# Moving the transposes of the gate weights and history rows from behind input block 7 to the middle of block 6 of the mixer

A Trainium2 kernel in raw Bass, reviewed for correctness before it was run.

## The reference

~~~python
import jax, jax.numpy as jnp
from jax import lax
import numpy as np
D_MODEL = 1024
BATCH = 1
SEQ = 256
DEPTH = 1
DEC_BATCH = 8
DEC_SEQ = 1
PAST_LEN = 2048
PAGE_SIZE = 128
N_BRANCH = 4
BR_WIDTH = D_MODEL // 2
N_GROUPS = 4
GROUP_CH = BR_WIDTH // N_GROUPS
CHUNK = 128
CONV_B_WIDTH = 3
POOL_WINDOWS = (2, 4, 8, 16)
POOL_STATE = max(POOL_WINDOWS) - 1
CONF_WIDTH = 31
N_EXPERTS = 64
TOP_K = 8
N_EXPERT_GROUPS = 8
TOPK_GROUPS = 4
D_EXPERT = D_MODEL // 4
D_SHARED = D_EXPERT
ROUTED_SCALE = 2.5
EPS = 1e-6
A_COLS = 2 * BR_WIDTH
B_COLS = 3 * BR_WIDTH
C_COLS = BR_WIDTH
D_COLS = 2 * BR_WIDTH
G_COLS = N_BRANCH * D_MODEL
IN_COLS = A_COLS + B_COLS + C_COLS + D_COLS + G_COLS
IN_SPLITS = (A_COLS, A_COLS + B_COLS, A_COLS + B_COLS + C_COLS, A_COLS + B_COLS + C_COLS + D_COLS)
kernel_name = "hybrid_gated_conv_pool_chunkmlp_moe_decoder_step"
def rmsnorm(x, g):
    x32 = x.astype(jnp.float32)
    y = x32 * lax.rsqrt(jnp.mean(x32 * x32, axis=-1, keepdims=True) + EPS)
    return (y * g.astype(jnp.float32)).astype(x.dtype)
def layernorm(x, g, b):
    x32 = x.astype(jnp.float32)
    mu = jnp.mean(x32, axis=-1, keepdims=True)
    xc = x32 - mu
    var = jnp.mean(xc * xc, axis=-1, keepdims=True)
    return (xc * lax.rsqrt(var + EPS) * g.astype(jnp.float32) + b.astype(jnp.float32)).astype(x.dtype)
def causal_depthwise_conv(x, prev, w):
    xp = jnp.concatenate([prev.astype(x.dtype), x], axis=1)
    y = lax.conv_general_dilated(xp, w[:, None, :].astype(x.dtype), (1,), 'VALID',
                                 dimension_numbers=('NWC', 'WIO', 'NWC'),
                                 feature_group_count=x.shape[-1])
    return y, xp[:, -(w.shape[0] - 1):]
def chunk_spatial_gate(v, w_s, b_s):
    bsz, t, c = v.shape
    n_chunks = -(-t // CHUNK)
    pad = n_chunks * CHUNK - t
    vp = jnp.pad(v, ((0, 0), (0, pad), (0, 0))).reshape(bsz, n_chunks, CHUNK, N_GROUPS, GROUP_CH)
    mask = jnp.tril(jnp.ones((CHUNK, CHUNK), dtype=bool))
    w = jnp.where(mask[None], w_s, 0).astype(v.dtype)
    s = jnp.einsum('gpq,bnqgc->bnpgc', w, vp) + jnp.transpose(b_s)[None, None, :, :, None].astype(v.dtype)
    return s.reshape(bsz, n_chunks * CHUNK, c)[:, :t]
def multi_scale_pool(p, prev, start_pos):
    bsz, t, c = p.shape
    xp = jnp.concatenate([prev.astype(p.dtype), p], axis=1)
    cs = jnp.pad(jnp.cumsum(xp.astype(jnp.float32), axis=1), ((0, 0), (1, 0), (0, 0)))
    end = cs[:, POOL_STATE + 1:]
    pos = start_pos + jnp.arange(t)
    outs = []
    for g, win in enumerate(POOL_WINDOWS):
        sl = slice(g * GROUP_CH, (g + 1) * GROUP_CH)
        s0 = POOL_STATE + 1 - win
        wsum = end[:, :, sl] - cs[:, s0:s0 + t, sl]
        cnt = jnp.minimum(win, pos + 1).astype(jnp.float32)[None, :, None]
        outs.append(wsum / cnt)
    mean = jnp.concatenate(outs, axis=-1)
    return (mean - p.astype(jnp.float32)).astype(p.dtype), xp[:, -POOL_STATE:]
def token_mixer(h, conv_prev, pool_prev, conf_prev, start_pos, w_in, sgu_ln_g, sgu_ln_b, sgu_w, sgu_b,
                conv_w, pool_w, pool_scale, conf_w, conf_b, conf_ln_g, conf_ln_b, w_branch, w_out):
    bsz, t, _ = h.shape
    z = h @ w_in
    za, zb, zc, zd, zg = jnp.split(z, IN_SPLITS, axis=-1)
    u, v = jnp.split(jax.nn.gelu(za, approximate=False), 2, axis=-1)
    v = layernorm(v, sgu_ln_g, sgu_ln_b)
    ya = u * chunk_spatial_gate(v, sgu_w, sgu_b)
    gate_b, gate_c, hb = jnp.split(zb, 3, axis=-1)
    conv_out, conv_state = causal_depthwise_conv(gate_c * hb, conv_prev, conv_w)
    yb = gate_b * conv_out
    pooled, pool_state = multi_scale_pool(zc, pool_prev, start_pos)
    yc = jnp.einsum('btgc,gcd->btgd', pooled.reshape(bsz, t, N_GROUPS, GROUP_CH), pool_w)
    yc = yc.reshape(bsz, t, BR_WIDTH) * pool_scale
    a, b = jnp.split(zd, 2, axis=-1)
    glu = a * jax.nn.sigmoid(b)
    dconv, conf_state = causal_depthwise_conv(glu, conf_prev, conf_w)
    yd = jax.nn.silu(layernorm(dconv + conf_b, conf_ln_g, conf_ln_b))
    branches = jnp.stack([ya, yb, yc, yd], axis=2)
    proj = jnp.einsum('btkc,kcd->btkd', branches, w_branch)
    gates = jax.nn.sigmoid(zg.reshape(bsz, t, N_BRANCH, D_MODEL))
    merged = jnp.sum(gates * proj, axis=2)
    return merged @ w_out, (conv_state, pool_state, conf_state, v)
def moe_ffn(h, router_w, router_bias, e_gate, e_up, e_down, s_gate, s_up, s_down):
    n = h.shape[0]
    scores = jax.nn.sigmoid((h @ router_w).astype(jnp.float32))
    biased = scores + router_bias.astype(jnp.float32)
    grp = biased.reshape(n, N_EXPERT_GROUPS, N_EXPERTS // N_EXPERT_GROUPS)
    grp_score = jnp.sum(lax.top_k(grp, 2)[0], axis=-1)
    _, grp_idx = lax.top_k(grp_score, TOPK_GROUPS)
    grp_mask = jnp.sum(jax.nn.one_hot(grp_idx, N_EXPERT_GROUPS, dtype=jnp.float32), axis=1) > 0
    expert_mask = jnp.repeat(grp_mask, N_EXPERTS // N_EXPERT_GROUPS, axis=1)
    _, idx = lax.top_k(jnp.where(expert_mask, biased, -jnp.inf), TOP_K)
    w = jnp.take_along_axis(scores, idx, axis=1)
    w = w / jnp.sum(w, axis=-1, keepdims=True) * ROUTED_SCALE
    gates = jnp.zeros((n, N_EXPERTS), jnp.float32).at[jnp.arange(n)[:, None], idx].set(w)
    hg = jnp.einsum('nd,edf->nef', h, e_gate)
    hu = jnp.einsum('nd,edf->nef', h, e_up)
    act = jax.nn.silu(hg) * hu * gates[:, :, None].astype(h.dtype)
    routed = jnp.einsum('nef,efd->nd', act, e_down)
    shared = (jax.nn.silu(h @ s_gate) * (h @ s_up)) @ s_down
    return routed + shared
def decoder_layer(x, c, conv_prev, pool_prev, conf_prev, start_pos, per_sequence_moe,
                  ada_w, ada_b, norm1_g, norm2_g, w_in, sgu_ln_g, sgu_ln_b, sgu_w, sgu_b,
                  conv_w, pool_w, pool_scale, conf_w, conf_b, conf_ln_g, conf_ln_b,
                  w_branch, w_out, router_w, router_bias, e_gate, e_up, e_down,
                  s_gate, s_up, s_down):
    mod = (jax.nn.silu(c) @ ada_w + ada_b)[:, None, :]
    shift1, scale1, gate1, shift2, scale2, gate2 = jnp.split(mod, 6, axis=-1)
    h = rmsnorm(x, norm1_g) * (1 + scale1) + shift1
    mix, new_states = token_mixer(h, conv_prev, pool_prev, conf_prev, start_pos, w_in, sgu_ln_g, sgu_ln_b,
                                  sgu_w, sgu_b, conv_w, pool_w, pool_scale, conf_w, conf_b,
                                  conf_ln_g, conf_ln_b, w_branch, w_out)
    x = x + gate1 * mix
    h = rmsnorm(x, norm2_g) * (1 + scale2) + shift2
    moe = lambda tok: moe_ffn(tok, router_w, router_bias, e_gate, e_up, e_down, s_gate, s_up, s_down)
    if per_sequence_moe:
        f = lax.map(moe, h)
    else:
        f = moe(h.reshape(-1, D_MODEL)).reshape(h.shape)
    x = x + gate2 * f
    return x, new_states
def setup_inputs(seed: int = 0) -> dict:
    key = jax.random.key(seed)
    ks = iter(jax.random.split(key, 48))
    f32 = jnp.float32
    def nrm(shape, scale):
        return jax.random.normal(next(ks), shape, f32) * scale
    def gain(shape):
        return 1.0 + nrm(shape, 0.05)
    L = DEPTH
    return {
        "x_prompt": nrm((BATCH, SEQ, D_MODEL), 1.0),
        "x_sample": nrm((DEC_BATCH, DEC_SEQ, D_MODEL), 1.0),
        "state_conv": nrm((L, DEC_BATCH, CONV_B_WIDTH - 1, BR_WIDTH), 1.0),
        "state_pool": nrm((L, DEC_BATCH, POOL_STATE, BR_WIDTH), 1.0),
        "state_conf": nrm((L, DEC_BATCH, CONF_WIDTH - 1, BR_WIDTH), 0.5),
        "c_prompt": nrm((BATCH, D_MODEL), 1.0),
        "c_sample": nrm((DEC_BATCH, D_MODEL), 1.0),
        "ada_w": nrm((L, D_MODEL, 6 * D_MODEL), 0.5 * D_MODEL ** -0.5),
        "ada_b": nrm((L, 6 * D_MODEL), 0.02),
        "norm1_g": gain((L, D_MODEL)),
        "norm2_g": gain((L, D_MODEL)),
        "w_in": nrm((L, D_MODEL, IN_COLS), D_MODEL ** -0.5),
        "sgu_ln_g": gain((L, BR_WIDTH)),
        "sgu_ln_b": nrm((L, BR_WIDTH), 0.02),
        "sgu_w": nrm((L, N_GROUPS, CHUNK, CHUNK), CHUNK ** -0.5),
        "sgu_b": 1.0 + nrm((L, N_GROUPS, CHUNK), 0.02),
        "conv_w": nrm((L, CONV_B_WIDTH, BR_WIDTH), CONV_B_WIDTH ** -0.5),
        "pool_w": nrm((L, N_GROUPS, GROUP_CH, GROUP_CH), GROUP_CH ** -0.5),
        "pool_scale": 1.0 + nrm((L, BR_WIDTH), 0.1),
        "conf_w": nrm((L, CONF_WIDTH, BR_WIDTH), CONF_WIDTH ** -0.5),
        "conf_b": nrm((L, BR_WIDTH), 0.02),
        "conf_ln_g": gain((L, BR_WIDTH)),
        "conf_ln_b": nrm((L, BR_WIDTH), 0.02),
        "w_branch": nrm((L, N_BRANCH, BR_WIDTH, D_MODEL), BR_WIDTH ** -0.5),
        "w_out": nrm((L, D_MODEL, D_MODEL), D_MODEL ** -0.5),
        "router_w": nrm((L, D_MODEL, N_EXPERTS), D_MODEL ** -0.5),
        "router_bias": nrm((L, N_EXPERTS), 0.01),
        "e_gate": nrm((L, N_EXPERTS, D_MODEL, D_EXPERT), D_MODEL ** -0.5),
        "e_up": nrm((L, N_EXPERTS, D_MODEL, D_EXPERT), D_MODEL ** -0.5),
        "e_down": nrm((L, N_EXPERTS, D_EXPERT, D_MODEL), D_EXPERT ** -0.5),
        "s_gate": nrm((L, D_MODEL, D_SHARED), D_MODEL ** -0.5),
        "s_up": nrm((L, D_MODEL, D_SHARED), D_MODEL ** -0.5),
        "s_down": nrm((L, D_SHARED, D_MODEL), D_SHARED ** -0.5),
        "final_g": gain((D_MODEL,)),
    }
def reference(x_prompt, x_sample, state_conv, state_pool, state_conf, c_prompt, c_sample,
              ada_w, ada_b, norm1_g, norm2_g, w_in, sgu_ln_g, sgu_ln_b, sgu_w, sgu_b,
              conv_w, pool_w, pool_scale, conf_w, conf_b, conf_ln_g, conf_ln_b,
              w_branch, w_out, router_w, router_bias, e_gate, e_up, e_down,
              s_gate, s_up, s_down, final_g):
    bp = x_prompt.shape[0]
    dt = x_prompt.dtype
    yp, ys = x_prompt, x_sample
    conv_p, pool_p, conf_p = [], [], []
    conv_s, pool_s, conf_s, chunk_v_s = [], [], [], []
    for l in range(DEPTH):
        lw = (ada_w[l], ada_b[l], norm1_g[l], norm2_g[l], w_in[l], sgu_ln_g[l], sgu_ln_b[l], sgu_w[l], sgu_b[l],
              conv_w[l], pool_w[l], pool_scale[l], conf_w[l], conf_b[l], conf_ln_g[l], conf_ln_b[l],
              w_branch[l], w_out[l], router_w[l], router_bias[l], e_gate[l], e_up[l], e_down[l],
              s_gate[l], s_up[l], s_down[l])
        yp, (cp, pp, fp, _) = decoder_layer(
            yp, c_prompt,
            jnp.zeros((bp, CONV_B_WIDTH - 1, BR_WIDTH), dt),
            jnp.zeros((bp, POOL_STATE, BR_WIDTH), dt),
            jnp.zeros((bp, CONF_WIDTH - 1, BR_WIDTH), dt),
            0, True, *lw)
        ys, (cs, ps, fs, vs) = decoder_layer(
            ys, c_sample, state_conv[l], state_pool[l], state_conf[l], PAST_LEN, False, *lw)
        conv_p.append(cp); pool_p.append(pp); conf_p.append(fp)
        conv_s.append(cs); pool_s.append(ps); conf_s.append(fs); chunk_v_s.append(vs)
    y_prompt = rmsnorm(yp, final_g)
    y_sample = rmsnorm(ys, final_g)
    return (y_prompt, y_sample,
            jnp.stack(conv_p), jnp.stack(pool_p), jnp.stack(conf_p),
            jnp.stack(conv_s), jnp.stack(pool_s), jnp.stack(conf_s), jnp.stack(chunk_v_s))
_drawn_inputs = setup_inputs
def setup_inputs(seed=0):
    import zlib
    import numpy as np
    out = dict(_drawn_inputs(seed))
    spreads = {}
    factors = {'sgu_ln_b': 2.867,
     'sgu_b': 73.274,
     'conf_b': 4.214,
     'conf_ln_g': 18.982,
     'conf_ln_b': 38.515,
     'pool_scale': 10.096,
     'norm2_g': 3.296,
     'router_bias': 3.559}
    for name, (base, spread) in spreads.items():
        noise = np.random.default_rng([zlib.crc32(name.encode()), seed]).standard_normal(out[name].shape)
        drawn = base * np.exp(spread * noise) if base else spread * noise
        out[name] = __import__('jax').numpy.asarray(drawn.astype(out[name].dtype))
    for name, factor in factors.items():
        out[name] = (out[name] * factor).astype(out[name].dtype)
    return out
~~~

## The kernel before

This version passed the check below.

Parts that the change does not touch are left out, as marked.

~~~python
from contextlib import ExitStack
import numpy as np
import concourse.bass as bass
from concourse import mybir
F32 = mybir.dt.float32
F32R = mybir.dt.float32r
I32 = mybir.dt.int32
BF16 = mybir.dt.bfloat16
ALU = mybir.AluOpType
ACT = mybir.ActivationFunctionType
AX = mybir.AxisListType
P = 128
D = 1024
KT = D // P
BR = D // 2
CT = BR // P
SEQ = 256
NS = 8
TOK = SEQ + NS
TILES = [(0, P), (P, P), (2 * P, NS)]
NC_ROWS = NS + 1
HC, HP, HF = 2, 15, 30
NE = 64
NG = 8
TOPG = 4
FE = D // 4
EPS = 1e-6
ROUTED_SCALE = 2.5
BLK = 512
UNIT = BLK // 2
ADA_TILE = 32
ADA_COLS = BLK // 4
RING = 4
NBANK = 8
R_CONFW, R_CONVW, R_CONFB, R_CLNG, R_CLNB, R_PSC, R_N1G, R_ADAB = 0, 31, 34, 35, 36, 37, 38, 40
NPROW = 44
BR_ORDER = (2, 1, 0, 3)
BLOCKS = ([("win", j) for j in (1, 7, 6, 3, 4, 5, 2, 0)]
          + [x for k in BR_ORDER for x in (("win", 8 + 2 * k), ("win", 9 + 2 * k), ("br", k))]
          + [("out", 0), ("out", 1)])
SPLIT = [(kind, j, h) for kind, j in BLOCKS for h in range(2)]
SPLIT_AT = {u: i for i, u in enumerate(SPLIT)}
FIRST_UNIT = SPLIT[0]
K_HALVES = SPLIT[0:2]
FIRST_BRANCH = SPLIT_AT["win", 8 + 2 * BR_ORDER[0], 0]
PER_BRANCH = 6
AHEAD = 4
BEHIND = 3
MIX_JOBS = ((2, 0), (0, 0), (2, 1), (0, 1), (1, 0), (1, 1))
MIX_ORDER = (2, 0, 1)
FINAL_ORDER = (2, 0, 1)
X2_AT = {t: MIX_JOBS.index((t, 1)) + 1 for t in MIX_ORDER}
LIST_BANK = 7
STATE_BEHIND = {3: ["st_conf"], 5: ["st_conv"], 2: ["st_pool"]}
def jobs_of_mixer():
    out = ["cT", ("ada_first", 0)] + [("hT", m) for m in range(KT // 2)] + ["hT_samples", "prow0", ("modT", 0)]
    for kind, j in BLOCKS:
        if kind == "win" and j < 8:
            out += [("z", j, 0)] + STATE_BEHIND.get(j, []) + [("z", j, c) for c in range(1, CT)]
            if j == 1:
                out += [("ada_first", 1), ("modT", 1)]
            if j == 7:
                out += ["wsT"] + [("hist", n) for n in range(4)] + [("vt", t) for t in range(3)]
            if j == 0:
                out += [("sg", g) for g in range(CT)]
                out += [("pw", g) for g in range(CT)]
        elif kind == "win":
            k, half = (j - 8) // 2, (j - 8) % 2
            means = half == 0 and k == BR_ORDER[3]
            out += (["cmean"] if means else []) + [("zg", k, 4 * half + c) for c in range(2)]
            out += (["cvar"] if means else []) + [("zg", k, 4 * half + c) for c in range(2, CT)]
            if half == 0:
                out.append(("ada", 4 + 2 * BR_ORDER.index(k)))
        elif kind == "br":
            n = BR_ORDER.index(j)
            out += [("pr", j, d) for d in range(4)] + [("ada", 5 + 2 * n)] + [("pr", j, d) for d in range(4, KT)]
    for t, j in MIX_JOBS:
        out.append(("mix", t, j))
        if (t, j) == (0, 1):
            out += [("h2T", 2, h) for h in range(2)]
    out += [("h2T", 0, h) for h in range(2)] + ["logit_first"] + [("h2T", MIX_ORDER[-1], h) for h in range(2)]
    out += ["logit", ("shared_gate", 0), "slot", ("shared_up", 0), "order", ("shared_gate", 1), "sort_turn", "sort", ("shared_up", 1), "lists"]
    return out
JOBS = jobs_of_mixer()
JOB = {name: i for i, name in enumerate(JOBS)}
FIRST_BANK = (LIST_BANK - JOB["lists"]) % NBANK
def bank_of(name):
    return (JOB[name] + FIRST_BANK) % NBANK, JOB[name] // NBANK
def last_job(u, q):
    kind, j, h = u
    if kind == "br":
        return "pr", j, 4 * h + 2 * q + 1
    if kind == "out":
        return "mix", MIX_JOBS[-1][0], j
    if j < 8:
        return "z", j, 2 * h + q
    return "zg", (j - 8) // 2, 4 * (j % 2) + 2 * h + q
BIG = 4096.0
OUTSIDE = 4096.0
CAP = P
ROUNDS = -(-TOK // CAP)
UNROLL = 4
NPARAM = 8
HALF = CAP // 2
QUARTER = CAP // 4
FIXED = 2
GROUPS = NE // UNROLL - 1
LIGHT_GROUPS = 2
FULL_GROUPS = GROUPS - LIGHT_GROUPS
ROWS_OF_JOB = (CAP, QUARTER, HALF, QUARTER)
ROWS_OF_LIGHT_JOB = (QUARTER, HALF, QUARTER, HALF)
ROWS_OF_FIRST_JOB = (CAP, CAP, QUARTER, HALF)
LARGE = FIXED + FULL_GROUPS
OVER_QUARTER = LARGE + FULL_GROUPS + 2 * LIGHT_GROUPS + 1
SHARED_FROM = 3
RANK_SCALE = float(1 << 20)
LAST = NE // UNROLL - 1
SUMS_FROM = SHARED_FROM + 2
SUMMED = LAST - SUMS_FROM
SCATTERED = NE - UNROLL - SUMMED
SUM_STEPS = 12
LAST_ROWS_AT = (0, 0, HALF, QUARTER)
LAST_BANKS = ((5, 6), (0, 1))
SAMPLE_BANK = LIST_BANK
SAMPLE_TILE = 32
SLOTF = 2 * KT * FE + 2 * D
LISTC = 6
TOK_HI = 256
def bass_decoder_step(nc, x_prompt, x_sample, state_conv, state_pool, state_conf, c_prompt, c_sample,
# ... lines 130 to 135 left out
    with ExitStack() as ctx:
        def sb(name, shape, dt=F32):
            return ctx.enter_context(nc.sbuf_tensor(name, shape, dt))
# ... lines 139 to 146 left out
        def sem(name):
            return ctx.enter_context(nc.semaphore(name))
        psum = ctx.enter_context(nc.psum_tensor("psum", [P, NBANK, 512], F32))
# ... lines 150 to 163 left out
        AT_GLUP = used[0]
        gluP = take(CT * (HF + TOK)).rearrange("p (c t) -> p c t", c=CT)
        zcP = take(CT * (HP + TOK)).rearrange("p (c t) -> p c t", c=CT)
        AT_CGP = used[0]
        cgP = take(CT * (HC + TOK)).rearrange("p (c t) -> p c t", c=CT)
        convH = take(CT * NS * HC).rearrange("p (c s h) -> p c s h", c=CT, h=HC)
        poolH = take(CT * NS * HP).rearrange("p (c s h) -> p c s h", c=CT, h=HP)
        confH = take(CT * NS * HF).rearrange("p (c s h) -> p c s h", c=CT, h=HF)
        x_sb = sb("x_sb", [P, 3, D])
        xn = sb_twin("xn", [P, 3, D])
# ... lines 174 to 179 left out
        AT_V = CT * TOK
        AT_LN, AT_SGU = AT_V + 3 * BR, AT_V + 5 * BR
        dcv = mid[:, 0:CT * TOK].rearrange("p (c t) -> p c t", c=CT)
        v_sb = mid[:, AT_V:AT_LN].rearrange("p (t c) -> p t c", t=3)
        lnv = mid[:, AT_LN:AT_SGU].rearrange("p (a c) -> p a c", a=2)
        sgub, poolw, wsT = [mid[:, AT_SGU + n * BR:AT_SGU + (n + 1) * BR].rearrange("p (g q) -> p g q", g=CT) for n in range(3)]
        crow = mid[0:NC_ROWS, 0:D]
        ada_room = mid[:, AT_V:AT_V + KT * BLK]
# ... lines 188 to 306 left out
        S = {n: sem(n) for n in names}
# ... lines 308 to 407 left out
        def _(sp):
            sp.dma_start(crow[0:NS], c_sample).then_inc(S["ld_c"], 16)
            sp.dma_start(crow[NS:NC_ROWS], c_prompt).then_inc(S["ld_c"], 16)
            def load(dst, src, name):
                sp.dma_start(dst, src).then_inc(S[name], 16)
            def load_ada(j):
                src = ada_w[0, :, j * BLK:(j + 1) * BLK].rearrange("(k p) n -> p k n", p=P)
# ... lines 415 to 524 left out
            for m, t in enumerate(FINAL_ORDER):
                t0, n = TILES[t]
                sp.wait_ge(S["fin_ready"], m + 1)
                dst = y_sample[:, 0, :] if t == 2 else y_prompt[0, t0:t0 + n, :]
                sp.dma_start(dst, x_sb[0:n, t, :]).then_inc(S["out_done"], 16)
            sp.wait_ge(S["out_done"], 3 * 16)
        @block.gpsimd
        def _(pool):
# ... lines 533 to 579 left out
            g.memset(sc[:], 0.0).then_inc(S["consts"], 1)
            pool.wait_ge(S["ld_stage"], 5 * 16)
            g.affine_select(out=wsr, in_=wsr, compare_op=ALU.is_ge, fill=0.0, base=0,
                            pattern=[[0, CT], [-1, P]], channel_multiplier=1).then_inc(S["wg_masked"], 1)
            with nc.allow_non_contiguous_dma(reason="history rows"):
                g.dma_start(conv_s[0, :, 0:HC - 1, :], state_conv[0, :, 1:HC, :]).then_inc(S["states_done"], 16)
                g.dma_start(pool_s[0, :, 0:HP - 1, :], state_pool[0, :, 1:HP, :]).then_inc(S["states_done"], 16)
                g.dma_start(conf_s[0, :, 0:HF - 1, :], state_conf[0, :, 1:HF, :]).then_inc(S["states_done"], 16)
            def spread(i):
                await_freed(pool, ("ada", 5 + 2 * i))
                if i == 0:
                    await_freed(pool, "wsT")
                if i == 2:
                    pool.wait_ge(S["g2_rows"], 1)
# ... lines 594 to 673 left out
        def _(pe):
            mm = nc.tensor.matmul
            def claim(name):
                b, before = bank_of(name)
                need(pe, bank_free[b], before)
                return psum[:, b, :]
            def full(ins, name):
                ins.then_inc(bank_full[bank_of(name)[0]], 1)
            def parts(kind, j, h, q=None):
# ... lines 683 to 688 left out
            def mm3(out, a, b, start, stop):
                for x, y in ((0, 0), (0, 1), (1, 0)):
                    last = mm(out, a[x], b[y], start=start and x == y == 0, stop=stop and x == 1)
                return last
            def turn(out, src, rows):
                return nc.tensor.transpose(out, src, ident[0:rows, 0:rows])
            pe.wait_ge(S["consts"], 1)
            pe.wait_ge(S["c_silu"], 1)
            out = claim("cT")
            for k in range(KT):
                last = turn(out[:, k * NC_ROWS:(k + 1) * NC_ROWS], crow[:, k * P:(k + 1) * P], NC_ROWS)
            full(last, "cT")
            await_freed(pe, "cT")
            def ada_first(half, pairs):
                if pairs[0] == 0:
                    claim(("ada_first", half))
                out = psum[:, bank_of(("ada_first", half))[0], :]
                for k in range(2 * pairs[0], 2 * pairs[-1] + 2):
# ... lines 707 to 713 left out
                    else:
                        full(last, ("ada_first", half))
            def first_mod_turned(half):
                out = claim(("modT", half))
                for a in range(2):
                    pe.wait_ge(S["first_mod_ready"], 2 * half + a + 1)
                    last = turn(out[:, a * P:(a + 1) * P], first_mod[:, 2 * a + half, :], P)
                full(last, ("modT", half))
            def ada(j):
                pe.wait_ge(ada_full[j % 4], 16 * (j // 4 + 2))
                w = ada_view(j)
                out = claim(("ada", j))
                for k in range(KT):
                    for q in range(4):
                        last = mm(out[q * ADA_TILE:q * ADA_TILE + NC_ROWS, 0:ADA_COLS], cT[:, k, 0:NC_ROWS], w[:, k, q * ADA_COLS:(q + 1) * ADA_COLS],
                                  start=(k == 0), stop=(k == KT - 1), tile_position=(0, q * ADA_TILE))
                full(last, ("ada", j))
            def rows_turned(m):
                out = claim(("hT", m))
                for a in range(2):
                    k = 2 * m + a
                    for t in range(2):
                        last = turn(out[:, a * SEQ + t * P:a * SEQ + (t + 1) * P], xn[:, t, k * P:(k + 1) * P], P)
                full(last, ("hT", m))
            ada_first(0, range(2))
            pe.wait_ge(S["x_norm"], 3)
# ... lines 740 to 742 left out
            rows_turned(3)
            out = claim("hT_samples")
            for k in range(KT):
                last = turn(out[:, k * NS:(k + 1) * NS], xn[0:NS, 2, k * P:(k + 1) * P], NS)
            full(last, "hT_samples")
            pe.wait_ge(S["ld_prow"], 9 * 16)
            out = claim("prow0")
            for c in range(CT):
                last = turn(out[:, c * NPROW:(c + 1) * NPROW], prow[:, c * P:(c + 1) * P], NPROW)
            full(last, "prow0")
            ada_first(0, range(3, 4))
            first_mod_turned(0)
            def first_columns(half, cs, ks):
                j = FIRST_UNIT[1]
                w = {c: [x[:, :, (c % 2) * P:(c % 2 + 1) * P] for x in parts("win", j, half, c // 2)] for c in cs}
                if half == 0 and ks[0] == 0:
                    for c in cs:
                        claim(("z", j, c))
                for k in ks:
                    pe.wait_ge(S["h_split"], CT * half + k + 1)
                    for c in cs:
                        last = mm3(psum[:, bank_of(("z", j, c))[0], 0:TOK], [x[:, k, :] for x in w[c]],
                                   [as_r(hT_hi[:, CT * half + k, :]), as_r(hT[:, CT * half + k, :])],
                                   start=(half == k == 0), stop=(half == 1 and k == CT - 1))
                        if half == 1 and k == CT - 1:
                            full(last, ("z", j, c))
                return last
            first_columns(0, (0, 1), range(CT)).then_inc(S["first_half_used"], 1)
            ada_first(1, range(3))
            first_columns(0, (2,), range(CT))
            ada_first(1, range(3, 4))
            first_columns(0, (3,), range(2))
            first_mod_turned(1)
            first_columns(0, (3,), range(2, CT)).then_inc(S["first_half_used"], 1)
            first_columns(1, (0, 1), range(CT))
            first_columns(1, (2, 3), range(CT))
            STATE_AFTER = {("z", 3, 1): ("st_conf", ("z", 6, CT - 1), gluP, SEQ, HF + NS),
                           ("z", 5, 1): ("st_conv", ("z", 4, CT - 1), cgP, SEQ, HC + NS),
                           ("z", 2, 1): ("st_pool", ("z", 5, CT - 1), zcP, SEQ, HP + NS)}
            def columns(j, names, first=0):
                for c, name in enumerate(names, first):
                    if name in STATE_AFTER:
                        state(*STATE_AFTER[name])
                    w = parts("win", j, c // 2, c % 2)
                    out = claim(name)
                    for k in range(KT):
                        last = mm3(out[:, 0:TOK], [x[:, k, :] for x in w], [as_r(hT_hi[:, k, :]), as_r(hT[:, k, :])],
                                   start=(k == 0), stop=(k == KT - 1))
                    full(last, name)
            def state(name, made_of, src, at, n):
                await_freed(pe, made_of)
                out = claim(name)
                for c in range(CT):
                    last = turn(out[0:n, c * P:(c + 1) * P], src[:, c, at:at + n], P)
                full(last, name)
            for j in (7, 6, 3, 4, 5, 2, 0):
                columns(j, [("z", j, c) for c in range(CT)])
                if j == 7:
                    pe.wait_ge(S["wg_masked"], 1)
                    out = claim("wsT")
                    for c in range(CT):
                        last = turn(out[:, c * P:(c + 1) * P], wsr[:, c, :], P)
                    full(last, "wsT")
                    pe.wait_ge(S["ld_stage"], 5 * 16)
                    for n, rows in enumerate((NS * HC, NS * HP, 4 * HF, 4 * HF)):
                        out = claim(("hist", n))
                        for c in range(CT):
                            last = turn(out[:, c * rows:(c + 1) * rows], hist[0:rows, n, c * P:(c + 1) * P], rows)
                        full(last, ("hist", n))
                    await_freed(pe, ("z", 1, CT - 1))
                    for t, (t0, n) in enumerate(TILES):
                        out = claim(("vt", t))
                        for c in range(CT):
                            last = turn(out[0:n, c * P:(c + 1) * P], v_cols[:, c, t0:t0 + n], P)
                        full(last, ("vt", t))
            pe.wait_ge(S["v_ready"], 1)
            pe.wait_ge(S["ws_ready"], 1)
            for c in range(CT):
                out = claim(("sg", c))
                for t in range(2):
                    mm(out[:, t * P:(t + 1) * P], v_sb[:, t, c * P:(c + 1) * P], wsT[:, c, :], start=True, stop=True)
                last = mm(out[:, SEQ:TOK], v_sb[0:NS, 2, c * P:(c + 1) * P], wdiag[:, c, :], start=True, stop=True)
                full(last, ("sg", c))
            pe.wait_ge(S["ld_param"], NPARAM * 16)
            pe.wait_ge(S["pooled_ready"], CT)
            for c in range(CT):
                out = claim(("pw", c))
                full(mm(out[:, 0:TOK], poolw[:, c, :], ybr[:, 2, c, :], start=True, stop=True), ("pw", c))
            for n, k in enumerate(BR_ORDER):
                if n == 3:
                    pe.wait_ge(S["dconv_ready"], 1)
                    out = claim("cmean")
                    for c in range(CT):
                        last = mm(out[:, 0:TOK], cmean[:, :], dcv[:, c, :], start=(c == 0), stop=(c == CT - 1))
                    full(last, "cmean")
                columns(8 + 2 * k, [("zg", k, c) for c in range(2)])
                if n == 3:
                    pe.wait_ge(S["sq_ready"], 1)
                    out = claim("cvar")
                    for c in range(CT):
                        last = mm(out[:, 0:TOK], cmean[:, :], tmpT[:, c, :], start=(c == 0), stop=(c == CT - 1))
                    full(last, "cvar")
                columns(8 + 2 * k, [("zg", k, c) for c in range(2, CT)], 2)
                ada(4 + 2 * n)
                columns(9 + 2 * k, [("zg", k, CT + c) for c in range(CT)])
                pe.wait_ge(S["y_split"], n + 1)
                for d in range(KT):
                    if d == CT:
                        ada(5 + 2 * n)
                    w = parts("br", k, d // 4, d // 2 % 2)
                    out = claim(("pr", k, d))
                    at = d % 2 * P
                    for c in range(CT):
                        last = mm3(out[:, 0:TOK], [x[:, c, at:at + P] for x in w], [as_r(y_hi[:, c, :]), as_r(ybr[:, k, c, :])],
                                   start=(c == 0), stop=(c == CT - 1))
                    full(last, ("pr", k, d))
            def turn_h(t):
                t0, n = TILES[t]
                pe.wait_ge(S["h2_ready"], MIX_ORDER.index(t) + 1)
                for h in range(2):
                    out = claim(("h2T", t, h))
                    for k in range(4 * h, 4 * h + 4):
                        last = turn(out[:, (k % 4) * n:(k % 4 + 1) * n], xn[0:n, t, k:D:KT], n)
                    full(last, ("h2T", t, h))
            def mix(t, j, h, ks):
                t0, n = TILES[t]
# ... lines 869 to 875 left out
            for t in MIX_ORDER:
                claim(("mix", t, 0))
            for ks in (range(CT), range(CT, KT)):
                for t in MIX_ORDER:
                    mix(t, 0, 0, ks)
            for t, j in MIX_JOBS:
                if j:
                    claim(("mix", t, j))
                    mix(t, j, 0, range(KT))
                full(mix(t, j, 1, range(KT)), ("mix", t, j))
                if (t, j) == (0, 1):
                    turn_h(2)
# ... lines 888 to 893 left out
            await_freed(pe, ("h2T", MIX_ORDER[0], 1))
            out = claim("logit_first")
            logits(out, MIX_ORDER[0], range(KT))
            await_freed(pe, ("h2T", MIX_ORDER[1], 1))
            full(logits(out, MIX_ORDER[1], range(KT)), "logit_first")
            turn_h(MIX_ORDER[2])
            out = claim("logit")
            for h in range(2):
                await_freed(pe, ("h2T", MIX_ORDER[2], h))
                last = logits(out, MIX_ORDER[2], range(4 * h, 4 * h + 4))
            full(last, "logit")
            def shared_product(name, a, j, ks=range(KT)):
                if ks[0] == 0:
                    claim((name, j))
                out = psum[:, bank_of((name, j))[0], :]
                for k in ks:
                    last = mm(out[:, 0:TOK], sh_gu[:, k, a, j:FE:2], hT[:, k, :], start=(k == 0), stop=(k == KT - 1))
                if ks[-1] == KT - 1:
                    full(last, (name, j))
            pe.wait_ge(S["sh_load"], 32)
            shared_product("shared_gate", 0, 0)
            shared_product("shared_up", 1, 0, range(6))
            out = claim("slot")
            slot_of = [out[:, t * NE:(t + 1) * NE] for t in range(3)]
            in_all = out[:, 3 * NE:4 * NE]
# ... lines 919 to 926 left out
            for t in range(3):
                last = mm(in_all, ones[:, :], sel[:, t, :], start=(t == 0), stop=(t == 2))
            full(last, "slot")
            shared_product("shared_up", 1, 0, range(6, KT))
            def order_of_experts():
                pe.wait_ge(S["sort_rank"], 1)
                out = claim("order")
                full(mm(out[:, 0:NE], expert[:, :], to_job[:, 0, :], start=True, stop=True), "order")
            def turn_for_sort():
                pe.wait_ge(S["sort_in"], 1)
                out = claim("sort_turn")
                for t in range(3):
                    last = turn(out[:, t * P:(t + 1) * P], slot_gate[:, t].rearrange("p a e -> p (a e)"), P)
                full(last, "sort_turn")
            def sort():
                await_freed(pe, "sort_turn")
                out = claim("sort")
                for t in range(3):
                    last = mm(out[:, t * P:(t + 1) * P], slot_gate_T[:, t, :], to_job[:].rearrange("p a e -> p (a e)"), start=True, stop=True)
                full(last, "sort")
            def token_list(i, j):
                e = UNROLL * i + j
# ... lines 949 to 957 left out
                last.then_inc(S["list_done"], 1)
            claim("lists")
            token_list(0, 0)
            shared_product("shared_gate", 0, 1, range(2))
# ... lines 962 to 982 left out
            def turn_rows(i, j):
# ... lines 984 to 987 left out
                for k in range(KT):
                    last = turn(psum[:, 5 + k // 4, (k % 4) * P:(k % 4 + 1) * P], xg[j][:, k:D:KT], P)
                last.then_inc(S["xt_done"], 1)
            def up(i, j, ks):
# ... lines 992 to 1010 left out
            def turn_act(i, j):
# ... lines 1012 to 1014 left out
                if rows_used(i, j) == QUARTER:
                    turn(psum[:, 2, 0:P], act[:, j % 2, 0:P], P).then_inc(S["tact_done"], 1)
                    return
                for h in range(2):
# ... lines 1019 to 1175 left out
        def _(ac):
            n_chain = [0]
            def link(ins):
                n_chain[0] += 1
                ins.then_inc(S["act_chain"], 1)
                ac.wait_ge(S["act_chain"], n_chain[0])
            def load(dst, src, name):
                ac.dma_start(dst, src).then_inc(S[name], 16)
            F = nc.scalar.activation
            load(x_sb[:, 0:2, :], x_prompt[0].rearrange("(t p) d -> p t d", p=P), "ld_x")
# ... lines 1186 to 1234 left out
            for half in range(2):
# ... lines 1236 to 1243 left out
                split_until(2 * half + 2)
            def z_out(j, func, dst, reader):
                for c in range(CT):
                    while_pe_on("win", j, c // 2, c % 2)
# ... lines 1248 to 1253 left out
                    if c == 0 and j == 5:
                        state_rows("st_conv", st_conv, HC, conv_p, conv_s)
            def state_rows(name, rows, h, prompt, sample):
                b = await_full(ac, name)
                free(F(rows[0:h + NS, :], b[0:h + NS, :], ACT.Copy), name)
                await_freed(ac, name)
                ac.dma_start(prompt[0, 0], rows[0:h, :]).then_inc(S["st_stored"], 16)
                ac.dma_start(sample[0, :, h - 1, :], rows[h:h + NS, :]).then_inc(S["st_stored"], 16)
            z_out(1, ACT.Gelu, lambda c: v_cols[:, c, :], None)
            z_out(7, ACT.Sigmoid, lambda c: tmpT[:, c, :], None)
# ... lines 1264 to 1384 left out
            def raw_out(j):
# ... lines 1386 to 1398 left out
                else:
                    F(raw_rows[rows, a, 0:BLK], psum[CAP - n:CAP, 3, :], ACT.Copy).then_inc(S["bank3_copied"], 1)
                    ac.wait_ge(S["down_done"], 2 * e + 2)
                    ac.wait_ge(S["bank4_gated"], j + 1)
# ... lines 1403 to 1436 left out
            F(sqrt_first[:], epsc[:], ACT.Sqrt)
            for m, t in enumerate(FINAL_ORDER):
                n = TILES[t][1]
                ac.wait_ge(S["fin_red"], m + 1)
# ... lines 1441 to 1443 left out
        def _(ve):
            n_chain = [0]
            V = nc.vector
# ... lines 1447 to 1514 left out
            link(V.reciprocal(st[:, :, 2], st[:, :, 1]))
            for t, (t0, n) in enumerate(TILES):
                V.tensor_scalar(xn[0:n, t, :], x_sb[0:n, t, :], st[0:n, t, 2:3], None, ALU.mult).then_inc(S["x_norm"], 1)
            for half in range(2):
# ... lines 1519 to 1526 left out
            def v_stats(t):
                n = TILES[t][1]
                b = await_full(ve, ("vt", t))
                link(V.bn_stats(bns[0:n, t, 0:6], b[0:n, :]))
                return V.bn_aggr(st[0:n, t, 4:6], bns[0:n, t, 0:6])
            def v_scaled(t):
                n = TILES[t][1]
                free(V.tensor_scalar(v_sb[0:n, t, :], psum[0:n, bank_of(("vt", t))[0], :], st[0:n, t, 4:5], st[0:n, t, 7:8], ALU.subtract, ALU.mult), ("vt", t))
            def v_affine(t, a, op):
                n = TILES[t][1]
                return V.tensor_tensor(v_sb[0:n, t, :], v_sb[0:n, t, :], lnv[0:n, a, :], op)
            def sample_conv(c):
                w = prm[:, c, R_CONFW:R_CONFW + HF].unsqueeze(1).to_broadcast([P, NS, HF])
                link(V.tensor_tensor(prod, confH[:, c, :, :], w, ALU.mult))
                link(V.tensor_reduce(dcv[:, c, SEQ:], prod, AX.X, ALU.add))
                link(V.scalar_tensor_tensor(dcv[:, c, SEQ:], gluP[:, c, HF + SEQ:], col(c, R_CONFW + HF), dcv[:, c, SEQ:], ALU.mult, ALU.add))
                mark(V.tensor_scalar(dcv[:, c, SEQ:], dcv[:, c, SEQ:], col(c, R_CONFB), None, ALU.add))
            short = [0] * CT
            def short_taps(h):
                for c in range(CT):
                    w = col(c, R_CONVW + h)
                    past = convH[:, c, :, h] if h < HC else cgP[:, c, HC + SEQ:]
                    if h == 0:
                        V.tensor_scalar(ybr[:, 1, c, 0:SEQ], cgP[:, c, 0:SEQ], w, None, ALU.mult)
# ... lines 1551 to 1554 left out
                        short[c] = mark(V.scalar_tensor_tensor(ybr[:, 1, c, SEQ:], past, w, ybr[:, 1, c, SEQ:], ALU.mult, ALU.add))
            def pooled(c):
                win = 2 << c
                await_freed(ve, ("z", 5, c))
                src = zcP[:, c, :]
                for r in range(c + 1):
                    d = 1 << r
                    dst = sums[:, r % 2, :]
                    link(V.tensor_tensor(dst[:, 2 * d - 1:HP + SEQ], src[:, 2 * d - 1:HP + SEQ], src[:, d - 1:HP + SEQ - d], ALU.add))
                    src = dst
                own = zcP[:, c, HP:HP + SEQ]
                V.scalar_tensor_tensor(ybr[:, 2, c, win - 1:SEQ], src[:, HP + win - 1:HP + SEQ], 1.0 / win, own[:, win - 1:], ALU.mult, ALU.subtract)
                link(V.tensor_tensor(src[:, HP:HP + win - 1], src[:, HP:HP + win - 1], rc[:, 0:win - 1], ALU.mult))
                V.tensor_tensor(ybr[:, 2, c, 0:win - 1], src[:, HP:HP + win - 1], own[:, 0:win - 1], ALU.subtract)
                new = zcP[:, c, HP + SEQ:]
                part = prod[:, :, 0]
                if win > 2:
                    link(V.tensor_reduce(part, poolH[:, c, :, HP - win + 1:HP], AX.X, ALU.add))
                else:
                    link(V.tensor_copy(part, poolH[:, c, :, HP - 1]))
                link(V.tensor_tensor(part, part, new, ALU.add))
                V.scalar_tensor_tensor(ybr[:, 2, c, SEQ:], part, 1.0 / win, new, ALU.mult, ALU.subtract).then_inc(S["pooled_ready"], 1)
            taps = [0] * CT
            def conf_taps(h):
                for c in range(CT):
                    w = col(c, R_CONFW + h)
                    if h == 0:
                        taps[c] = mark(V.tensor_scalar(dcv[:, c, 0:SEQ], gluP[:, c, 0:SEQ], w, col(c, R_CONFB), ALU.mult, ALU.add))
                    else:
                        ve.wait_ge(S["dve_chain"], taps[c])
                        taps[c] = mark(V.scalar_tensor_tensor(dcv[:, c, 0:SEQ], gluP[:, c, h:h + SEQ], w, dcv[:, c, 0:SEQ], ALU.mult, ALU.add))
            for c in range(CT):
                while_pe_on("win", 1, c // 2, c % 2)
            ve.wait_ge(S["ld_param"], NPARAM * 16)
            for c in range(CT):
                last = V.tensor_scalar(wdiag[:, c, :], ident[0:NS, 0:NS], w00[:, c:c + 1], None, ALU.mult)
            last.then_inc(S["ws_ready"], 1)
            for c in range(CT):
                while_pe_on("win", 7, c // 2, c % 2)
            b = await_full(ve, "wsT")
            free(V.tensor_copy(wsT.rearrange("p g q -> p (g q)"), b[:, :]), "wsT")
            for n, (dst, rows) in enumerate(((convH.rearrange("p c s h -> p c (s h)"), NS * HC),
                                             (poolH.rearrange("p c s h -> p c (s h)"), NS * HP),
                                             (confH[:, :, 0:4, :].rearrange("p c s h -> p c (s h)"), 4 * HF),
                                             (confH[:, :, 4:8, :].rearrange("p c s h -> p c (s h)"), 4 * HF))):
                b = await_full(ve, ("hist", n))
                free(V.tensor_copy(dst, b[:, 0:CT * rows].rearrange("p (c r) -> p c r", c=CT)), ("hist", n))
            for t in range(3):
                last = v_stats(t)
            last.then_inc(S["v_mean"], 1)
            for c in range(CT):
                b = await_full(ve, ("z", 6, c))
                await_freed(ve, ("z", 7, c))
                free(V.tensor_tensor(gluP[:, c, HF:], b[:, 0:TOK], tmpT[:, c, :], ALU.mult), ("z", 6, c))
                while_pe_on("win", 6, c // 2, c % 2)
                if c == 2:
                    ve.wait_ge(S["v_std"], 1)
                    link(V.reciprocal(st[:, :, 7], st[:, :, 6]))
                    for t in range(3):
                        last = v_scaled(t)
            for c in range(CT):
                while_pe_on("win", 3, c // 2, c % 2)
                if c < 3:
                    await_freed(ve, ("vt", c))
                    link(v_affine(c, 0, ALU.mult))
                    last = v_affine(c, 1, ALU.add)
                if c == 2:
                    last.then_inc(S["v_ready"], 1)
            await_freed(ve, ("z", 6, CT - 1))
            for c in range(CT):
                b = await_full(ve, ("z", 4, c))
                await_freed(ve, ("z", 3, c))
                free(V.tensor_tensor(cgP[:, c, HC:], b[:, 0:TOK], tmpT[:, c, :], ALU.mult), ("z", 4, c))
                while_pe_on("win", 4, c // 2, c % 2)
                sample_conv(c)
            await_freed(ve, ("z", 4, CT - 1))
            for c in range(CT):
                while_pe_on("win", 5, c // 2, c % 2)
                if c <= HC:
                    short_taps(c)
            for c in range(CT):
                b = await_full(ve, ("z", 2, c))
                ve.wait_ge(S["dve_chain"], short[c])
                free(V.tensor_tensor(ybr[:, 1, c, :], b[:, 0:TOK], ybr[:, 1, c, :], ALU.mult), ("z", 2, c))
                while_pe_on("win", 2, c // 2, c % 2)
                if c < 2:
                    pooled(c)
            for c in range(CT):
                while_pe_on("win", 0, c // 2, c % 2)
                if c < 2:
                    pooled(2 + c)
            for c in range(CT):
                b = await_full(ve, ("sg", c))
                V.tensor_tensor(ybr[:, 0, c, 0:SEQ].rearrange("p (t q) -> p t q", t=2), b[:, 0:SEQ].rearrange("p (t q) -> p t q", t=2),
                                sgub[:, c:c + 1, :].to_broadcast([P, 2, P]), ALU.add)
# ... lines 1650 to 1661 left out
            def more_taps(n):
                for h in range(next_tap[0], next_tap[0] + n):
                    conf_taps(h)
                next_tap[0] += n
            for n, k in enumerate(BR_ORDER):
                if n == 3:
                    b = await_full(ve, "cmean")
# ... lines 1669 to 1712 left out
                if 0 < n < 3:
                    ve.wait_ge(S["sg_used"], n * KT // 2)
            assert next_tap[0] == HF + 1
            merged_low(3)
            lows_until(2 * len(SPLIT))
# ... lines 1718 to 2078 left out
_INS = ["x_prompt", "x_sample", "state_conv", "state_pool", "state_conf", "c_prompt", "c_sample",
# ... lines 2080 to 2083 left out
_OUTS = [(1, SEQ, D), (NS, 1, D), (1, 1, HC, BR), (1, 1, HP, BR), (1, 1, HF, BR),
         (1, NS, HC, BR), (1, NS, HP, BR), (1, NS, HF, BR), (1, NS, 1, BR)]
def kernel(**inputs):
# ... lines 2087 to 2090 left out
    for name in _INS:
        a = np.ascontiguousarray(inputs[name])
        arrays[f"in_{name}"] = a
        args.append(nc.dram_tensor(f"in_{name}", a.shape, F32, kind="ExternalInput").ap())
    for i, shape in enumerate(_OUTS):
        args.append(nc.dram_tensor(f"out_{i}", shape, F32, kind="ExternalOutput").ap())
    args.append(nc.dram_tensor("h_table", (TOK, D), F32, kind="Internal").ap())
    args.append(nc.dram_tensor("y_even", (TOK, D), F32, kind="Internal").ap())
    args.append(nc.dram_tensor("y_odd", (TOK, D), F32, kind="Internal").ap())
# ... lines 2100 to 2103 left out
~~~

## The change

The masked gate weights (`wsT`) and four groups of history rows (`hist`) are turned on the TensorEngine and copied out by the VectorEngine. The change moves this work later, from straight after the columns of block 7 to the gap between columns 1 and 2 of block 6. The transposes of `v` and their statistics then come directly after block 7, and the loads of the staged rows get more time to land. The job list that assigns PSUM banks, the TensorEngine order and the VectorEngine order are all changed to the same sequence.

~~~diff
--- before.py
+++ after.py
@@ -51,17 +51,18 @@
 FINAL_ORDER = (2, 0, 1)
 X2_AT = {t: MIX_JOBS.index((t, 1)) + 1 for t in MIX_ORDER}
 LIST_BANK = 7
 STATE_BEHIND = {3: ["st_conf"], 5: ["st_conv"], 2: ["st_pool"]}
+PARAMETER_JOBS = ["wsT"] + [("hist", n) for n in range(4)]
 def jobs_of_mixer():
     out = ["cT", ("ada_first", 0)] + [("hT", m) for m in range(KT // 2)] + ["hT_samples", "prow0", ("modT", 0)]
     for kind, j in BLOCKS:
         if kind == "win" and j < 8:
-            out += [("z", j, 0)] + STATE_BEHIND.get(j, []) + [("z", j, c) for c in range(1, CT)]
+            out += [("z", j, 0)] + STATE_BEHIND.get(j, []) + [("z", j, 1)] + (PARAMETER_JOBS if j == 6 else []) + [("z", j, c) for c in range(2, CT)]
             if j == 1:
                 out += [("ada_first", 1), ("modT", 1)]
             if j == 7:
-                out += ["wsT"] + [("hist", n) for n in range(4)] + [("vt", t) for t in range(3)]
+                out += [("vt", t) for t in range(3)]
             if j == 0:
                 out += [("sg", g) for g in range(CT)]
                 out += [("pw", g) for g in range(CT)]
         elif kind == "win":
@@ -794,22 +795,26 @@
                 out = claim(name)
                 for c in range(CT):
                     last = turn(out[0:n, c * P:(c + 1) * P], src[:, c, at:at + n], P)
                 full(last, name)
+            def parameters_turned():
+                pe.wait_ge(S["wg_masked"], 1)
+                out = claim("wsT")
+                for c in range(CT):
+                    last = turn(out[:, c * P:(c + 1) * P], wsr[:, c, :], P)
+                full(last, "wsT")
+                pe.wait_ge(S["ld_stage"], 5 * 16)
+                for n, rows in enumerate((NS * HC, NS * HP, 4 * HF, 4 * HF)):
+                    out = claim(("hist", n))
+                    for c in range(CT):
+                        last = turn(out[:, c * rows:(c + 1) * rows], hist[0:rows, n, c * P:(c + 1) * P], rows)
+                    full(last, ("hist", n))
             for j in (7, 6, 3, 4, 5, 2, 0):
-                columns(j, [("z", j, c) for c in range(CT)])
+                columns(j, [("z", j, c) for c in range(2)])
+                if j == 6:
+                    parameters_turned()
+                columns(j, [("z", j, c) for c in range(2, CT)], 2)
                 if j == 7:
-                    pe.wait_ge(S["wg_masked"], 1)
-                    out = claim("wsT")
-                    for c in range(CT):
-                        last = turn(out[:, c * P:(c + 1) * P], wsr[:, c, :], P)
-                    full(last, "wsT")
-                    pe.wait_ge(S["ld_stage"], 5 * 16)
-                    for n, rows in enumerate((NS * HC, NS * HP, 4 * HF, 4 * HF)):
-                        out = claim(("hist", n))
-                        for c in range(CT):
-                            last = turn(out[:, c * rows:(c + 1) * rows], hist[0:rows, n, c * P:(c + 1) * P], rows)
-                        full(last, ("hist", n))
                     await_freed(pe, ("z", 1, CT - 1))
                     for t, (t0, n) in enumerate(TILES):
                         out = claim(("vt", t))
                         for c in range(CT):
@@ -1590,24 +1595,27 @@
                 last = V.tensor_scalar(wdiag[:, c, :], ident[0:NS, 0:NS], w00[:, c:c + 1], None, ALU.mult)
             last.then_inc(S["ws_ready"], 1)
             for c in range(CT):
                 while_pe_on("win", 7, c // 2, c % 2)
-            b = await_full(ve, "wsT")
-            free(V.tensor_copy(wsT.rearrange("p g q -> p (g q)"), b[:, :]), "wsT")
-            for n, (dst, rows) in enumerate(((convH.rearrange("p c s h -> p c (s h)"), NS * HC),
-                                             (poolH.rearrange("p c s h -> p c (s h)"), NS * HP),
-                                             (confH[:, :, 0:4, :].rearrange("p c s h -> p c (s h)"), 4 * HF),
-                                             (confH[:, :, 4:8, :].rearrange("p c s h -> p c (s h)"), 4 * HF))):
-                b = await_full(ve, ("hist", n))
-                free(V.tensor_copy(dst, b[:, 0:CT * rows].rearrange("p (c r) -> p c r", c=CT)), ("hist", n))
+            def parameters_out():
+                b = await_full(ve, "wsT")
+                free(V.tensor_copy(wsT.rearrange("p g q -> p (g q)"), b[:, :]), "wsT")
+                for n, (dst, rows) in enumerate(((convH.rearrange("p c s h -> p c (s h)"), NS * HC),
+                                                 (poolH.rearrange("p c s h -> p c (s h)"), NS * HP),
+                                                 (confH[:, :, 0:4, :].rearrange("p c s h -> p c (s h)"), 4 * HF),
+                                                 (confH[:, :, 4:8, :].rearrange("p c s h -> p c (s h)"), 4 * HF))):
+                    b = await_full(ve, ("hist", n))
+                    free(V.tensor_copy(dst, b[:, 0:CT * rows].rearrange("p (c r) -> p c r", c=CT)), ("hist", n))
             for t in range(3):
                 last = v_stats(t)
             last.then_inc(S["v_mean"], 1)
             for c in range(CT):
                 b = await_full(ve, ("z", 6, c))
                 await_freed(ve, ("z", 7, c))
                 free(V.tensor_tensor(gluP[:, c, HF:], b[:, 0:TOK], tmpT[:, c, :], ALU.mult), ("z", 6, c))
                 while_pe_on("win", 6, c // 2, c % 2)
+                if c == 1:
+                    parameters_out()
                 if c == 2:
                     ve.wait_ge(S["v_std"], 1)
                     link(V.reciprocal(st[:, :, 7], st[:, :, 6]))
                     for t in range(3):
~~~

## The check

The check is the build for the chip, then a run in the instruction-level simulator with its race detector on. The run must end, and the outputs must be finite and agree with the reference within bounds. The ways it can end:

A. it passes
B. a data race: two accesses to the same memory (SBUF, PSUM or DRAM) that nothing orders, a PSUM bank conflict among them
C. a semaphore race: a wait that different increments can meet, or an increment or clear that is not ordered with a wait and can change what the wait sees
D. deadlock or hang: instructions wait on each other for ever, whether the build finds the cycle, the simulator stops, or the run times out
E. NaN or inf turns up in an output or on the way
F. wrong values: finite, but they differ from the reference by more than the check allows
G. a read of memory that was never written or still holds another tile's data, or an access out of bounds
H. the build refuses the kernel: no space, an operand or instruction that the hardware rules do not allow, or a check of the builder such as low-precision accumulation
I. the chip stops the program with an error

## The review, before the run

**Bank order, the riskiest part.** `bank_of` gives a job bank `(JOB + FIRST_BANK) % 8`. `claim` waits for `JOB // 8` frees of that bank, so a job can start only when the job eight places earlier has been freed.

Counting the new list:
- `cT` is 0 and `("ada_first", 0)` is 1.
- `hT` takes 2–5, `hT_samples` 6, `prow0` 7 and `modT 0` 8.
- `z1` takes 9–12, `ada_first 1` 13, `modT 1` 14 and `z7` 15–18.
- `vt 0..2` now take 19–21, then `z6,0` 22 and `z6,1` 23.
- `wsT` is 24, `hist 0..3` are 25–28, and `z6,2` and `z6,3` are 29 and 30.

The claims on the TensorEngine in this stretch need:
- 19, 20 and 21 need 11, 12 and 13 (`z1,2`, `z1,3`, `ada_first 1`). These are all earlier work.
- 22 and 23 need `modT 1` and `z7,0`. `wsT` needs `z7,1`, `hist 0` needs `z7,2` and `hist 1` needs `z7,3`. ScalarE frees the `z7` columns without depending on this stretch.
- `hist 2` (27) needs job 19, which is `vt 0`: three frees of that bank, from jobs 3, 11 and 19.
- `hist 3` (28) needs `vt 1`, and `z6,2` (29) needs `vt 2`.

**Who frees `vt`.** `v_stats` reads the bank but does not free it. The free is in `v_scaled(t)`. In the code shown, that is called only under `if c == 2` in the VectorEngine's block-6 loop, after `b = await_full(ve, ("z", 6, c))` for c = 2. `z6,2` comes after `parameters_turned()` on the TensorEngine.

**The cycle.**
- VectorEngine at c = 1 enters `parameters_out()`. It takes `wsT`, `hist 0` and `hist 1`, then stops at `await_full(ve, ("hist", 2))`.
- TensorEngine stops at `claim(("hist", 2))`, waiting for the free of `vt 0`.
- That free is issued by the VectorEngine only in trip c = 2, behind its present wait.

Placing `parameters_out()` later in the VectorEngine loop would not help by itself. Trip c = 2 first waits for `z6,2`, which the TensorEngine reaches only after `hist 2` and `hist 3`.

The old list had `vt` at 24–26 and `z6` at 27–30. The first claim needing a `vt` free was `st_conf` at 32, safely after `z6,2`. Five jobs now stand between `z6,1` and `z6,2`, so the ring of eight wraps onto `vt` too early.

**Checked and sound.**
- Jobs 19–30 are a permutation and the total count is unchanged. `FIRST_BANK`, `LIST_BANK` and every later bank stay put.
- `columns(..., 2)` passes `first=2`, so `parts` still gets the right half and quarter. `STATE_AFTER` keys on column 1 and still fires.
- Each moved job keeps one `full` and one `free`.
- `vt` still waits for `await_freed(pe, ("z", 1, CT - 1))` before reading `v_cols`.
- Consumers of the moved data would be ordered. The claim of `z3,3` (35) follows the free of `hist 2`, and `z4,0` (36) follows `hist 3`. `sample_conv` runs after `await_full` of `z4`.
- `wsT` is copied before `v_ready`, which the TensorEngine awaits before the `sg` products.
- `spread(0)` still awaits `wsT`, so the staging area is not overwritten early by it.
- Dtypes, shapes and arithmetic are unchanged.

**Less certain.** The layout of `hist` and `wsr` is not shown. `gluP` columns 0 and 1 are now written before the history is turned, so a shared address would be a race seen before the stop. Nothing shown indicates sharing.

The place deserving least trust is `claim(("hist", n))` for n = 2 against the `v_scaled` call at c = 2.

A 2%, B 3%, C 1%, D 92%, E 0.5%, F 0.5%, G 0.5%, H 0.4%, I 0.1%

Forecast: D

## The result

The version deadlocked.

~~~text
DeadlockException: Deadlock detected!
simulate(): machine quiescent with 25 timeline(s) still parked — deadlock:
  core 0 I-109: parked on SemWait { wait: SyncWait { sync_type: semaphore, id: 107, ant_name: Some("bank_full7"), wait_mode: sem_ge_imm, wait_value: Some(4), wait_reg: None }, receive_overhead_ns: 0 }
  core 0 I-1575: parked on DeviceAcquire { device: Engine { engine: PE, component: WAIT_STAGE }, role: OTHER, parts: DeviceParts { mask: 65535, mode: 0 } }
  core 0 I-1575: parked on SemWait { wait: SyncWait { sync_type: semaphore, id: 112, ant_name: Some("bank_free4"), wait_mode: sem_ge_imm, wait_value: Some(3), wait_reg: None }, receive_overhead_ns: 29 }
  core 0 I-1576: parked on DeviceAcquire { device: Engine { engine: PE, component: WAIT_STAGE }, role: OTHER, parts: DeviceParts { mask: 65535, mode: 0 } }
  core 0 I-1577: parked on DeviceAcquire { device: Engine { engine: PE, component: WAIT_STAGE }, role: OTHER, parts: DeviceParts { mask: 65535, mode: 0 } }
  core 0 I-1578: parked on DeviceAcquire { device: Engine { engine: PE, component: WAIT_STAGE }, role: OTHER, parts: DeviceParts { mask: 65535, mode: 0 } }
  core 0 I-1580: parked on DeviceAcquire { device: Engine { engine: PE, component: WAIT_STAGE }, role: OTHER, parts: DeviceParts { mask: 65535, mode: 0 } }
  core 0 I-1581: parked on DeviceAcquire { device: Engine { engine: PE, component: WAIT_STAGE }, role: OTHER, parts: DeviceParts { mask: 65535, mode: 0 } }
  core 0 I-1582: parked on DeviceAcquire { device: Engine { engine: PE, component: WAIT_STAGE }, role: OTHER, parts: DeviceParts { mask: 65535, mode: 0 } }
  core 0 I-1583: parked on DeviceAcquire { device: Engine { engine: PE, component: WAIT_STAGE }, role: OTHER, parts: DeviceParts { mask: 65535, mode: 0 } }
  core 0 I-6476: parked on SemWait { wait: SyncWait { sync_type: semaphore, id: 106, ant_name: Some("bank_full6"), wait_mode: sem_ge_imm, wait_value: Some(4), wait_reg: None }, receive_overhead_ns: 8 }
  core 0 I-6478: parked on DeviceAcquire { device: Engine { engine: Activation, component: WAIT_STAGE }, role: OTHER, parts: DeviceParts { mask: 65535, mode: 0 } }
  core 0 I-6480: parked on DeviceAcquire { device: Engine { engine: Activation, component: WAIT_STAGE }, role: OTHER, parts: DeviceParts { mask: 65535, mode: 0 } }
  core 0 I-685: parked on SemWait { wait: SyncWait { sync_type: semaphore, id: 112, ant_name: Some("bank_free4"), wait_mode: sem_ge_imm, wait_value: Some(10), wait_reg: None }, receive_overhead_ns: 8 }
[cut]
~~~

## The repair

A later version passed the same check. Against the failing version:

~~~diff
--- before.py
+++ after.py
@@ -1608,24 +1608,23 @@
             for t in range(3):
                 last = v_stats(t)
             last.then_inc(S["v_mean"], 1)
             for c in range(CT):
                 b = await_full(ve, ("z", 6, c))
                 await_freed(ve, ("z", 7, c))
                 free(V.tensor_tensor(gluP[:, c, HF:], b[:, 0:TOK], tmpT[:, c, :], ALU.mult), ("z", 6, c))
                 while_pe_on("win", 6, c // 2, c % 2)
                 if c == 1:
-                    parameters_out()
-                if c == 2:
                     ve.wait_ge(S["v_std"], 1)
                     link(V.reciprocal(st[:, :, 7], st[:, :, 6]))
                     for t in range(3):
                         last = v_scaled(t)
+                    parameters_out()
             for c in range(CT):
                 while_pe_on("win", 3, c // 2, c % 2)
                 if c < 3:
                     await_freed(ve, ("vt", c))
                     link(v_affine(c, 0, ALU.mult))
                     last = v_affine(c, 1, ALU.add)
                 if c == 2:
                     last.then_inc(S["v_ready"], 1)
             await_freed(ve, ("z", 6, CT - 1))
~~~

## Which parts matter

Each of these was run through the same check:

- only the part of the repair at lines 1617 to 1618 (from `parameters_out()`) of the failing version: deadlocked, as before
- only the part of the repair at lines 1623 to 1623 (from `for c in range(CT):`) of the failing version: deadlocked, as before

## Why

**The fault.** The change puts `PARAMETER_JOBS` (`wsT` and four `hist` jobs) between `("z", 6, 1)` and `("z", 6, 2)` in the job list. Five extra jobs now separate the `vt` jobs from the point where their banks are freed. The ring of eight PSUM banks comes round to `vt` before that point.

**The numbers.** In the new list `vt` 0..2 are jobs 19–21, `z6` columns 0 and 1 are 22–23, `wsT` is 24, `hist` 0..3 are 25–28, and `z6` columns 2 and 3 are 29–30. Counting on to the end, `lists` is job 158, so `FIRST_BANK` is (7 − 158) mod 8 = 1. Job 27, `hist 2`, therefore takes bank (27 + 1) mod 8 = 4, and its `claim` needs 27 // 8 = 3 frees of that bank, from jobs 3, 11 and 19. Job 19 is `vt 0`.

**TensorEngine order.** It issues `z6,0` and `z6,1`, then `parameters_turned()`: `wsT`, `hist 0`, `hist 1`, and the claim of `hist 2`. `z6,2` comes after that.

**VectorEngine order.** It runs `v_stats` for the three tiles, which reads the `vt` banks without freeing them. In trip c = 1 of the block-6 loop it calls `parameters_out()`, which waits for `hist 2` after copying `wsT`, `hist 0` and `hist 1`. The free of `vt 0` is in `v_scaled(0)`, called only under `if c == 2:`, later in the same program.

So the TensorEngine waits for the free of `vt 0`. The VectorEngine holds that free behind its wait for `hist 2`, which the TensorEngine has not produced.

**The message.** I-1575 is parked on `bank_free4` with value 3, and also on the PE `WAIT_STAGE`; this matches the claim of `hist 2`. The waits on `bank_full6` and `bank_full7` for 4 match `z6,2` (job 29) and `z6,3` (job 30), which the TensorEngine never reaches. The wait on `bank_free4` for 10 matches job 75, `("ada", 5)`, which the Pool engine awaits in `spread`. These last three follow from the stop and do not cause it.

**The repair.** It moves the `v_std` wait, the reciprocal and the three `v_scaled` calls into trip c = 1, and calls `parameters_out()` after them. All three `vt` banks are then freed before the VectorEngine first waits for `wsT`. That meets the claims of `hist 2`, `hist 3` and `z6,2`, which need `vt` 0, 1 and 2. The cycle is gone, so this is a cure.

Both parts are needed, since each alone still deadlocked:
- The first part alone removes the early call and adds none; with `if c == 2:` gone as well, `v_scaled` runs in trip c = 1. Nothing then frees `wsT` or `hist`. By the count, job 32, `st_conf`, would wait for `wsT`'s free.
- The second part alone adds a later call but leaves the first in place, so the VectorEngine still stops at `hist 2` in trip c = 1.

Neither of the two parts of the repair is idle.

**Not settled.** The VectorEngine's own parked line is not among those printed. The bodies of `need`, `await_full`, `await_freed` and `free` are left out; the printed values fit the counting used here. The messages of the two partial runs are not shown, so where each stopped is inferred.

## On a chip

It would hang on a chip too, because the engines would wait on semaphore values that can never be reached; the Trainium skill's page "Debugging Trainium Hangs" lists an unsatisfiable set of semaphore waits as a cause of hangs. This rests on the code's order of waits and that page; no chip run is shown.

## The review in hindsight

The review was right, and in the right place. The deciding step was to number the new job list, find that `hist 2` (27) needs the free of job 19, and then ask who frees `vt`. It noted that "`v_stats` reads the bank but does not free it" and followed the free to `v_scaled` under `if c == 2`, behind the wait in trip c = 1.

It also saw that "Placing `parameters_out()` later in the VectorEngine loop would not help by itself", because trip c = 2 first waits for `z6,2`. The repair agrees: it brings `v_scaled` forward to c = 1 and does not merely delay the copies.

The review never evaluated `FIRST_BANK`. Doing so gives 1 and would have named the bank as 4; with the three frees that the review did count, that is exactly the wait the simulator printed. The verdict did not depend on it.

## What to carry to other kernels

When jobs are moved within a list that hands out a ring of banks, renumber the list and, for each claim that moved or whose job one ring length earlier changed, find that earlier job and the instruction that frees it. Then check that the freeing engine reaches that instruction before it waits for anything at or after the claim on the producing engine. Giving every engine the same job order is not enough: a bank read early may be freed much later, and that free is what the next claim needs.
